# A change to a kernel

A Trainium2 kernel in raw Bass. Each change is traced through the code before it is run; then its result is given, and at the end why.

## The inputs

From the reference program:

~~~python
D_MODEL = 1024
BATCH = 1
SEQ = 1024
DEPTH = 2
DEC_BATCH = 8
DEC_SEQ = 4
PAST_LEN = 512
PAGE_SIZE = 128
N_MIXERS = 2
N_A_LAYERS = (DEPTH + 1) // 2
N_B_LAYERS = DEPTH // 2
N_HEADS = 8
HEAD_DIM = D_MODEL // N_HEADS
N_KV_HEADS = 2
GROUP = N_HEADS // N_KV_HEADS
IDX_HEADS = 8
IDX_DIM = 64
TOPK_MAX = 256
Q_BLOCK = 128
POOL_WINDOWS = (2, 4, 8, 16)
N_POOL_GROUPS = len(POOL_WINDOWS)
POOL_GROUP_DIM = D_MODEL // N_POOL_GROUPS
POOL_STATE = max(POOL_WINDOWS) - 1
D_FF = 4 * D_MODEL
RMS_EPS = 1e-6
Q_W = N_HEADS * HEAD_DIM
KV_W = N_KV_HEADS * HEAD_DIM
QI_W = IDX_HEADS * IDX_DIM
PROJ_SPLITS = (Q_W, Q_W + KV_W, Q_W + 2 * KV_W, Q_W + 2 * KV_W + QI_W, Q_W + 2 * KV_W + QI_W + IDX_DIM)
D_PROJ = Q_W + 2 * KV_W + QI_W + IDX_DIM + IDX_HEADS
kernel_name = 'dsa_pool_hybrid_step'
_drawn_inputs = setup_inputs
def setup_inputs(seed: int = 0) -> dict:
    key = jax.random.key(seed)
    ks = jax.random.split(key, 24)
    f32 = jnp.float32
    n_pages = PAST_LEN // PAGE_SIZE
    n_used = DEC_BATCH * n_pages
    n_pool = n_used + n_used // 4
    def nrm(k, shape, s):
        return jax.random.normal(k, shape, f32) * s
    page_table = jax.random.permutation(ks[6], n_pool)[:n_used].reshape(DEC_BATCH, n_pages).astype(jnp.int32)
    return {
        'x_prompt': nrm(ks[0], (BATCH, SEQ, D_MODEL), 1.0),
        'x_sample': nrm(ks[1], (DEC_BATCH, DEC_SEQ, D_MODEL), 1.0),
        'cache_k': nrm(ks[2], (N_A_LAYERS, n_pool, PAGE_SIZE, N_KV_HEADS, HEAD_DIM), 1.0),
        'cache_v': nrm(ks[3], (N_A_LAYERS, n_pool, PAGE_SIZE, N_KV_HEADS, HEAD_DIM), 1.0),
        'cache_kidx': nrm(ks[4], (N_A_LAYERS, n_pool, PAGE_SIZE, IDX_DIM), 1.0),
        'state_pool': nrm(ks[5], (N_B_LAYERS, DEC_BATCH, POOL_STATE, D_MODEL), 1.0),
        'page_table': page_table,
        'c_prompt': nrm(ks[7], (BATCH, D_MODEL), 1.0),
        'c_sample': nrm(ks[8], (DEC_BATCH, D_MODEL), 1.0),
        'norm_mix_g': 1.0 + nrm(ks[9], (DEPTH, D_MODEL), 0.05),
        'norm_ffn_g': 1.0 + nrm(ks[10], (DEPTH, D_MODEL), 0.05),
        'w_mod': nrm(ks[11], (DEPTH, D_MODEL, 6 * D_MODEL), 0.5 * D_MODEL ** -0.5),
        'b_mod': nrm(ks[12], (DEPTH, 6 * D_MODEL), 0.02),
        'dsa_w_in': nrm(ks[13], (N_A_LAYERS, D_MODEL, D_PROJ), D_MODEL ** -0.5),
        'dsa_w_o': nrm(ks[14], (N_A_LAYERS, N_HEADS * HEAD_DIM, D_MODEL), (N_HEADS * HEAD_DIM) ** -0.5),
        'pool_w': nrm(ks[15], (N_B_LAYERS, N_POOL_GROUPS, POOL_GROUP_DIM, POOL_GROUP_DIM), POOL_GROUP_DIM ** -0.5),
        'pool_scale': 1.0 + nrm(ks[16], (N_B_LAYERS, D_MODEL), 0.1),
        'w_up': nrm(ks[17], (DEPTH, D_MODEL, D_FF), D_MODEL ** -0.5),
        'w_down': nrm(ks[18], (DEPTH, D_FF, D_MODEL), D_FF ** -0.5),
        'final_norm_g': 1.0 + nrm(ks[19], (D_MODEL,), 0.05),
    }
def setup_inputs(seed=0):
    import zlib
    import numpy as np
    out = dict(_drawn_inputs(seed))
    spreads = {}
    factors = {}
    for name, (base, spread) in spreads.items():
        noise = np.random.default_rng([zlib.crc32(name.encode()), seed]).standard_normal(out[name].shape)
        drawn = base * np.exp(spread * noise) if base else spread * noise
        out[name] = __import__('jax').numpy.asarray(drawn.astype(out[name].dtype))
    for name, factor in factors.items():
        out[name] = (out[name] * factor).astype(out[name].dtype)
    return out
~~~

## The kernel

This version passes the check below. Parts that the changes do not touch are left out, as marked.

~~~python
from contextlib import ExitStack
import numpy as np
import concourse.bass as bass
from concourse import mybir
ALU = mybir.AluOpType
ACT = mybir.ActivationFunctionType
F32 = mybir.dt.float32
F32R = mybir.dt.float32r
I32 = mybir.dt.int32
D = 1024
SEQ = 1024
NB = 8
DT = 4
# ... lines 14 to 16 left out
HEADS = 8
# ... lines 18 to 21 left out
ID = 64
# ... lines 23 to 26 left out
P = 128
KT8 = D // P
NS = NB * DT
ROWS = SEQ + NS
NC = 3
CW = ROWS // NC
LASTP = SEQ - 2 * CW
TILES = SEQ // P
# ... lines 35 to 61 left out
H2 = ROWS // 2
HQ = H2 // 2
KH = KT8 // 2
GROUPS = 4 * D // (2 * P)
KBLOCKS = GROUPS // KH
I_B11, I_T3, I_T1, I_T4, I_T2, I_B22, I_B21 = range(7)
D_P1, D_P7, D_P5, D_P4, D_P6, D_P3, D_P2 = range(7)
O_B11, O_T1, O_T2, O_B22, O_T3, O_B21, O_T4 = range(7)
HI_TURN = [0, 5, 6, 1, 2, 3, 4]
# ... lines 71 to 112 left out
        past = (past_b[:, None] == new_b[None, :]) & (past_s[:, None] >= PS + 1 + new_t[None, :] - w)
# ... lines 114 to 118 left out
def hybrid_step(nc, x_prompt, x_sample, cache_k, cache_v, cache_kidx, state_pool, page_table, c_prompt, c_sample,
# ... lines 120 to 122 left out
    with ctx:
        top = [(nc.sbuf_base + 63) // 64 * 64]
        def at(name, shape, dt, offset):
            assert offset + 4 * int(np.prod(shape[1:])) <= nc.sbuf_usable_end, name
            return nc.alloc_sbuf_tensor_at(name, shape, dt, offset=offset)
# ... lines 128 to 131 left out
        def region(start):
            here = [start]
            def put(name, shape, dt=F32):
                offset = here[0]
                here[0] = (offset + 4 * int(np.prod(shape[1:])) + 31) // 32 * 32
                return at(name, shape, dt, offset)
            return put
# ... lines 139 to 164 left out
        put = region(r1)
# ... lines 166 to 175 left out
        put = region(s1)
# ... lines 177 to 186 left out
        put = region(h1 + 8 * CW * NC)
# ... lines 188 to 195 left out
        ops = x.manual_sbuf_range[1]
        put = region(xb)
        c1, c5, u2 = (put(name, [P, H2]) for name in ("c1", "c5", "u2"))
        sp7 = put("sp7", [P, 7, H2])
        b12 = put("b12", [P, H2])
        put = region(xb)
        raw_a12, raw_a22, raw_a21, raw_a11 = (put(name, [P, KH, KH * P]) for name in (
            "raw_a12", "raw_a22", "raw_a21", "raw_a11"))
        assert b12.manual_sbuf_range[1] <= raw_a11.manual_sbuf_range[0] and raw_a11.manual_sbuf_range[1] <= ops
        OPB = 4 * KH * H2
        o32 = [at(f"o32_{i}", [P, KH, H2], F32, ops + 2 * OPB * i) for i in range(7)]
        olo = [at(f"olo_{i}", [P, KH, H2], F32R, ops + 2 * OPB * i) for i in range(7)]
        ohi = [at(f"ohi_{i}", [P, KH, H2], F32R, ops + 2 * OPB * i + OPB) for i in range(7)]
        out7 = [at(f"out7_{i}", [P, KH, H2], F32, ops + OPB * (6 + i)) for i in range(7)]
# ... lines 210 to 220 stand in the diff
            return rb + 2 * WB * (i if i < 4 else i + 4 if i < 8 else 15 - i)
# ... lines 222 to 227 stand in the diff
        dhi = [at(f"dhi_{i}", [P, KH, KH * P], F32R, d_base[i] + 4 * WB) for i in range(3)]
        acc2 = at("acc2", [P, 2, H2], F32, rb)
        gated2 = at("gated2", [P, KT8, NS], F32, rb + 24 * WB)
        put = region(r1)
        yrow = put("yrow", [P, 4, D])
        put = region(x.manual_sbuf_range[0])
# ... lines 234 to 248 left out
        put = region(s1)
# ... lines 250 to 252 left out
        put = region(s1)
# ... lines 254 to 263 left out
        put = region(qi.manual_sbuf_range[0])
# ... lines 265 to 267 left out
        put = region(r1)
# ... lines 269 to 275 left out
        put = region(kts.manual_sbuf_range[0])
# ... lines 277 to 280 left out
        put = region(r1)
# ... lines 282 to 285 left out
        pair = [ctx.enter_context(nc.psum_tensor(f"pair{i}", [P, 2, 512], F32)) for i in range(4)]
# ... lines 287 to 298 left out
        def sem(name):
            return ctx.enter_context(nc.semaphore(name))
# ... lines 301 to 330 left out
        kit_t, kit_done, logit_done, srelu_done = sem("kit_t"), sem("kit_done"), sem("logit_done"), sem("srelu_done")
        wb_done, wsel_done, sscore_done, qprep = sem("wb_done"), sem("wsel_done"), sem("sscore_done"), sem("qprep")
        smask_done, mk_mm, mk_done = sem("smask_done"), sem("mk_mm"), sem("mk_done")
        kts_t, kts_done, sqk_done = sem("kts_t"), sem("kts_done"), sem("sqk_done")
        sneg_done, sexp_done, sp_done = sem("sneg_done"), sem("sexp_done"), sem("sp_done")
        spt_t, spt_done, spv_done = sem("spt_t"), sem("spt_done"), sem("spv_done")
        srows_done, sres_t = sem("srows_done"), sem("sres_t")
        lg_ready, lg_relu, lg_used = sem("lg_ready"), sem("lg_relu"), sem("lg_used")
        qk_ready, neg_done, exp_done, rec_done, prob_done = (sem(n) for n in (
            "qk_ready", "neg_done", "exp_done", "rec_done", "prob_done"))
        p_t, p_copied, pv_ready, pv_empty = sem("p_t"), sem("p_copied"), sem("pv_ready"), sem("pv_empty")
# ... lines 342 to 417 left out
        def load_unit(sp, u, dst, src, first=False):
# ... lines 419 to 436 left out
        def norm_rows(pe):
            def ready(c, k):
# ... lines 439 to 442 left out
        def products(pe, out, slot, w, cols, ks, hi, lo, c, ready=None):
# ... lines 444 to 454 left out
        def residual(dve, g, c, d, layer, gate, ps=None):
# ... lines 456 to 482 left out
        def square(act, n, d, c):
            src = x[:, d, c * CW:(c + 1) * CW]
# ... lines 485 to 540 left out
        def roots(dve, n, lo, hi):
            done = 4 * ((hi + 511) // 512) if hi <= SEQ else TILES + 1
            dve.wait_ge(root_mm, (TILES + 1) * n + done)
            return wide(3)[:, lo:hi] if hi <= SEQ else bank(5)[:, lo - SEQ:hi - SEQ]
        def sample_scaled(dve, n, layer, shift, dst):
# ... lines 546 to 548 left out
            for t in range(DT):
                src = four(ts[:])[:, :, :, t]
# ... lines 551 to 556 left out
        def scaled(dve, n, i, layer, shift):
            c, d = divmod(i, KT8)
            w = CW if c < 2 else LASTP
            root = roots(dve, n, c * CW, c * CW + w)
            return dve.scalar_tensor_tensor(out=tt[:, i % 4, 0:w], in0=x[:, d, c * CW:c * CW + w],
                                            scalar=mod[:, layer, shift + 8 + d, 0:1],
                                            in1=root, op0=ALU.mult, op1=ALU.mult)
        def shifted(act, i, layer, shift, dst):
# ... lines 565 to 601 left out
        with nc.Block() as block:
            @block.sync
            def _(sp):
# ... lines 605 to 611 left out
                def load_x(i):
                    if i >= 4:
                        sp.wait_ge(xt_ready, i - 3)
                    src = x_prompt[0, i * P:(i + 1) * P, :] if i < TILES else x_sample.rearrange("b t d -> (b t) d")
# ... lines 616 to 1114 left out
        with nc.Block() as block:
# ... lines 1116 to 1137 left out
            def _(pe):
# ... lines 1139 to 1142 left out
                def product(p):
                    u, c = U_Q + p // NC, p % NC
                    if c == 0:
                        pe.wait_ge(hi_ready, u + 1)
                        pe.wait_ge(lo_ready, u + 1)
                    if p >= 4:
                        pe.wait_ge(down_empty, G_Q + p - 3)
                    products(pe, bank(2 + p % 4)[:, 0:CW], u % 2, P, slice(0, P), [(k, k) for k in range(KT8)],
                             hhi, hlo, c).then_inc(down_ready, 1)
# ... lines 1152 to 1377 left out
        with nc.Block() as block:
# ... lines 1379 to 1456 left out
            def _(dve):
# ... lines 1458 to 1496 left out
                for G in range(2):
                    dve.wait_ge(sres_t, G + 1)
                    for h in range(HEADS):
                        g = h // GROUP
                        src = bank(6 + G)[:, g * P:(g + 1) * P].rearrange("p (b h t) -> p h b t", h=HEADS, t=DT)
# ... lines 1502 to 1620 left out
        A11, A12, A21, A22 = range(4)
        A_POS = [0, 5, 4, 6]
        per_layer = {}
        counted = {}
        def lsem(signal, used, total):
            per_layer[signal.name] = total
            counted[signal.name] = used
            return signal
        DMA = 16
        a_in = [[lsem(s, n, DMA * GROUPS // 2) for s, n in pairs] for pairs in (
# ... lines 1631 to 1643 stand in the diff
        da_in = [lsem(s, n, DMA * KBLOCKS) for s, n in (
            (xrow_in[1], 32), (xrow_in[2], 32), (xrow_in[3], 32), (pt_in, 16))]
        o_in = [lsem(s, n, DMA * len(range(i, UNITS, 3))) for i, (s, n) in enumerate((
            (kpg_in[0], 256), (kpg_in[1], 256), (qit_in, 16)))]
        d_sum = lsem(qprep, 11, 4 * KBLOCKS)
        d_whi, d_ohi, d_olo = (lsem(s, n, UNITS) for s, n in ((a_counted, 124), (q_upper, 12), (q_rest, 12)))
        d_wlo, d_mm = lsem(pchain, 18, KH * UNITS), lsem(pv_ready, 16, KH * UNITS)
        d_read, d_pre = lsem(v_counted, 93, KH * (UNITS - 1)), lsem(krow_wi, 8, 3 * KH)
        x_late_in, x_early_in = lsem(mraw1_in[1], 208, DMA), lsem(mraw1_in[2], 208, DMA)
        x_final = lsem(wsel_done, 2, 2 * KT8)
        sq2_first, sq2_ready, sq2_used = lsem(sem("sq2_first"), 0, 2), lsem(krow_done, 9, 14), lsem(sem("sq2_used"), 0, 14)
# ... lines 1655 to 1661 stand in the diff
            r = 0 if w in (A11, A21) else KH * P
# ... lines 1663 to 1669 stand in the diff
        O_LAST = [max(p for p, (d, c) in enumerate(O_TURN) if d == j % KT8 and (c == 2) == (j >= KT8)) for j in range(16)]
        O_UNIT_AT = {O_LAST[j - 2]: j for j in range(2, 16)}
        def o_bank(p):
            return bank(1 + p % 4)
        with nc.Block() as block:
# ... lines 1675 to 1709 left out
            def _(pe):
                def row_parts(c, k):
                    pe.wait_ge(vlo, KT8 * c + k + 1)
                for p, (d, c) in enumerate(O_TURN):
# ... lines 1714 to 1719 left out
                    products(pe, o_bank(p)[:, 0:CW], u % 2, P, slice(0, P), [(k, k) for k in range(KT8)],
                             hhi, hlo, c, ready=row_parts if d < 2 else None).then_inc(down_ready, 1)
                norm_tensor(pe, 1)
            @block.vector
            def _(dve):
# ... lines 1725 to 1728 left out
                for i in range(24):
# ... lines 1730 to 1732 left out
                    dve.tensor_tensor(hlo[:, k, r], qt[:, k, r], hhi[:, k, r], ALU.subtract).then_inc(vlo, 1)
# ... lines 1734 to 1736 left out
        def mlp_block(layer):
            n_in, n_out = 2 * layer + 1, 2 * layer + 2
            SHIFT, SCALE, GATE = 24, 32, 40
            LAST = GROUPS - 1
            UL = UNITS - 7
            def past(signal, n):
# ... lines 1743 to 1748 stand in the diff
                return a.rearrange("p (q c) -> p q c", q=2)
# ... lines 1750 to 1756 stand in the diff
                return (O_T1, O_T2, O_B11)[v % 3]
            def square_turn():
# ... lines 1759 to 1761 left out
            FIRSTS = [SQUARES.index((KH, h)) for h in range(2)]
            def ring_place(i):
                return i - sum(f < i for f in FIRSTS)
            with nc.Block() as block:
                @block.sync
                def _(sp):
# ... lines 1768 to 1773 stand in the diff
                        sp.wait_ge(*past(h_t, 4 * g + 1))
                        spill(g, D_P7, sp7[:, I_T3, :])
                        sp.wait_ge(*past(h_done, 4 * g + 3))
                        spill(g, D_P1, sp7[:, I_B11, :])
                        sp.wait_ge(*past(h_t, 4 * g + 2))
                        spill(g, D_P5, sp7[:, I_T1, :])
                        sp.wait_ge(*past(h_t, 4 * g + 3))
                        spill(g, D_P6, sp7[:, I_T2, :])
                    def spill_last(g):
                        sp.wait_ge(*past(h_done, 4 * g + 4))
# ... lines 1784 to 1786 left out
                    def load_ring(g, w):
                        if g > LAST:
                            return
                        free = slot_free(g, A_POS[w])
                        if free > 0:
                            sp.wait_ge(*past(u_mm, free))
                        load_up(sp, layer, g, w)
                    def load_operand(v):
                        kb, i = divmod(v, 7)
                        if v < 3:
                            sp.wait_ge(*past(u_mm, 7 * LAST + oslot(v) + 1))
# ... lines 1798 to 1800 left out
                        sp.dma_start(flat(o32[oslot(v)]), hid[v]).then_inc(o_in[v % 3], 16)
                    def load_down(kb, w, dst):
                        r = (2 * kb + (w in (A12, A22))) * KH * P
                        c = KH * P * (w in (A21, A22))
                        sp.dma_start(dst[:], w_down[layer, r:r + KH * P, c:c + KH * P].rearrange(
                            "(k p) c -> p k c", p=P)).then_inc(da_in[w], 16)
                    for d in range(2):
# ... lines 1808 to 1818 stand in the diff
                        if g == 2:
                            sp.wait_ge(*past(x_scaled, 16))
                            sp.wait_ge(*past(x_rest_st, 16 * (KT8 - 2)))
                            load_down(0, A11, raw_a11)
                        if g == LAST:
                            load_operand(0)
                            load_operand(1)
                            sp.wait_ge(*past(u_mm, 7 * LAST + O_T3 + 1))
# ... lines 1827 to 1871 left out
                @block.scalar
                def _(act):
# ... lines 1874 to 1925 stand in the diff
                        act.wait_ge(*past(u_mm, 7 * g + 7))
                        act.wait_ge(*past(sp_st[D_P2], 16 * g))
                        act.wait_ge(*past(h_t, 4 * g))
                        act.activation(two(a), dbank(3 * g), ACT.Relu).then_inc(r21_done, 1)
                        act.wait_ge(*past(r21_done, g + 1))
                        act.activation(a, a, ACT.Square).then_inc(h_done, 1)
                    def down_hi(v):
                        kb, i = divmod(v, 7)
                        src = {D_P1: raw_a11, D_P7: d32[v % 3], D_P5: raw21(kb), D_P4: raw_a22, D_P6: raw_a22,
                               D_P3: d32[v % 3], D_P2: raw_a12}[i]
                        if i in (D_P1, D_P4, D_P2):
                            act.wait_ge(*past(da_in[{D_P1: A11, D_P4: A22, D_P2: A12}[i]], 16 * (kb + 1)))
                        else:
                            act.wait_ge(*past(d_sum, 4 * kb + {D_P7: 1, D_P5: 2, D_P6: 3, D_P3: 4}[i]))
                        if v < 3:
                            act.wait_ge(*past(u_mm, 7 * LAST + (0, 3, 7)[v] if v else 7 * (LAST - 1) + 6))
                        else:
                            act.wait_ge(*past(d_mm, 4 * (v - 2)))
                        act.activation(dhi[v % 3][:], src[:], ACT.Copy).then_inc(d_whi, 1)
                    def operand_hi(v):
# ... lines 1946 to 1971 stand in the diff
                            copy5(g)
# ... lines 1973 to 1979 stand in the diff
                            operand_hi(0)
                        up_hi(g + 1, 6)
                        up_hi(g + 1, 1)
                        squared(g, 1, sp7[:, I_B22, :], r22_done)
                        up_hi(g + 1, 2)
# ... lines 1985 to 1995 left out
                    for i, (t, h) in enumerate(SQUARES):
                        src = x[:, t, h * H2:(h + 1) * H2]
                        act.wait_ge(*past(x_final, i + 1))
                        if i in FIRSTS:
                            act.wait_ge(*past(d_mm, 4 * (UNITS - 2)))
                            act.activation(acc2[:, h, :], src, ACT.Square).then_inc(sq2_first, 1)
                        else:
# ... lines 2003 to 2005 left out
                            act.activation(sq2[:, k % 4, :], src, ACT.Square).then_inc(sq2_ready, 1)
                        if n_out == 4 and (t, 1 - h) in SQUARES[:i]:
                            act.wait_ge(*past(sq2_first, 2))
                            act.wait_ge(*past(sq2_ready, ring_place(i) + 1 if i not in FIRSTS else ring_place(i)))
                            act.activation(x[:, t, :], x[:, t, :], ACT.Copy,
                                           scale=gains[:, 32 + t:33 + t]).then_inc(hf_ready, 1)
# ... lines 2012 to 2022 stand in the diff
                        src = {D_P1: raw_a11, D_P7: d32[v % 3], D_P5: raw21(kb), D_P4: raw_a22, D_P6: raw_a22,
                               D_P3: d32[v % 3], D_P2: raw_a12}[i]
                        pool.wait_ge(*past(d_whi, v + 1))
                        for mp in range(KH):
                            c = slice(mp * P, (mp + 1) * P)
                            pool.tensor_tensor(dlo[v % 3][:, :, c], src[:, :, c], dhi[v % 3][:, :, c],
                                               ALU.subtract).then_inc(d_wlo, 1)
                    for i, (t, h) in enumerate(SQUARES):
                        if i in FIRSTS:
                            continue
                        k = ring_place(i)
                        pool.wait_ge(*past(sq2_first, h + 1))
                        pool.wait_ge(*past(sq2_ready, k + 1))
                        pool.wait_ge(*past(sq2_used, k))
# ... lines 2037 to 2075 stand in the diff
                            b = 3 * g + (0, 1, 0, 1, 0, 2, 0)[pos]
                            product(pair[b % 4], rhi[s], rlo[s], ohi[pos], olo[pos], slice(0, P),
                                    pos in (0, 1, 5)).then_inc(u_mm, 1)
# ... lines 2079 to 2105 left out
                def _(dve):
                    def weight_sums(g):
                        if g > LAST:
                            return
                        def free(pos):
                            if slot_free(g, pos) > 0:
                                dve.wait_ge(*past(u_mm, slot_free(g, pos)))
                        a11, s1, s2, s4, a21, a12, a22 = (r32[ring(g, pos)][:] for pos in range(7))
                        dve.wait_ge(*past(a_in[g % 2][A21], 16 * (g // 2 + 1)))
                        dve.wait_ge(*past(a_in[g % 2][A22], 16 * (g // 2 + 1)))
                        free(1)
# ... lines 2117 to 2133 stand in the diff
                                                 scalar=mod[:, layer, SCALE + k, 0:1], in1=root, op0=ALU.mult,
                                                 op1=ALU.mult).then_inc(x_scaled, 1)
                    def samples():
                        four = lambda a: a.rearrange("p k (b t) -> p k b t", t=DT)
                        chain(dve, dve.tensor_tensor(ts2[:], x[:, :, SEQ:ROWS], roots(dve, n_in, SEQ, ROWS).unsqueeze(1)
                                                     .to_broadcast([P, KT8, NS]), ALU.mult), "v", vchain)
                        for t in range(DT):
# ... lines 2141 to 2147 stand in the diff
                                                        four(ts2[:, ks, :])[:, :, :, t],
# ... lines 2149 to 2179 stand in the diff
                        dve.wait_ge(*past(sp_st[D_P5], 16 * g))
                        dve.tensor_tensor(t1, b12[:], b11, ALU.subtract).then_inc(h_t, 1)
                        dve.wait_ge(*past(h_t, 4 * g + 2))
                        dve.wait_ge(*past(sp_st[D_P6], 16 * g))
                        dve.tensor_tensor(t2, b22, t1, ALU.subtract).then_inc(h_t, 1)
                    def hidden_last(g):
                        dve.wait_ge(*past(h_done, 4 * g + 4))
                        dve.wait_ge(*past(h_t, 4 * g + 3))
                        dve.wait_ge(*past(sp_st[D_P4], 16 * g))
                        dve.tensor_tensor(sp7[:, I_T4, :], sp7[:, I_B21, :], sp7[:, I_T2, :], ALU.subtract
                                          ).then_inc(h_t, 1)
# ... lines 2191 to 2270 left out
                    def last_p2(mp):
                        n = KH * (UL + D_P2) + mp
                        dve.wait_ge(*past(d_mm, n + 1))
                        dve.wait_ge(*past(d_pre, 3 * KH))
                        a = two(x[:, mp, 0:H2])
# ... lines 2276 to 2312 stand in the diff
                        read22(g)
                        if g == LAST:
                            operand_lo(0)
                        read11(g)
                        hidden_sums(g)
# ... lines 2318 to 2558 left out
        with nc.Block() as block:
# ... lines 2560 to 2599 left out
            def _(sp):
                for i in range(TILES + 1):
                    r = row_part(i)
                    sp.wait_ge((y_copied, y_scaled)[i % 2], i // 2 + 1)
                    dst = y_prompt[0, i * P:(i + 1) * P, :] if i < TILES else y_sample.rearrange("b t d -> (b t) d")
# ... lines 2605 to 2647 left out
~~~

## The check

Each version is built for the chip and then run in the instruction-level simulator with its race detector on. The run must end, and the outputs must be finite and agree with the reference within bounds. A version can fail by a data race, a semaphore race, a deadlock, NaN or inf, wrong values, a read of memory that it has not written, or a refusal by the build. The simulator fills memory that was never written with NaN and refuses most reads of bytes that still belong to an earlier tile. The race detector takes semaphore waits and drains, with what follows from them, as order. Queue order serves between TensorE's matmuls and transposes, except in the row-tile case below; on another engine it does not order a compute instruction's write after an earlier compute instruction's read, whatever the distance. It also counts as data races, when nothing orders them, two engines on one PSUM bank and 32-partition quadrant, reads included; two matmuls from different row tiles of one tiling mode into one bank and quadrant; and two Pool instructions in which different Q7 cores both read or both write the same 16 partitions, the cores being counted from each operand's start partition. A wait on an engine's compute instruction covers its earlier compute instructions. Most reads of SBUF or PSUM bytes last written under another tensor's name are refused, padding included.

## Change 1, to the kernel above

~~~diff
--- before.py
+++ after.py
@@ -210,11 +210,13 @@
         raw_a21_0 = at("raw_a21_0", [P, KH, KH * P], F32, ops + OPB * (6 + 3))
         sq2 = at("sq2", [P, 4, H2], F32, ops + OPB * 13)
         x12 = at("x12", [P, KH, H2], F32, ops + OPB * 13)
-        put = region(ops + OPB * 12)
+        x11 = at("x11", [P, KH, H2], F32, ops + OPB * 4)
+        x21 = at("x21", [P, KH, H2], F32, ops + OPB * 12)
+        put = region(ops + OPB * 3)
         diag2 = put("diag2", [P, TILES + 1, P])
         ts2 = put("ts2", [P, KT8, NS])
         norm2 = [put(f"norm2_{i}", [P, TILES + 1]) for i in range(4)]
-        assert norm2[3].manual_sbuf_range[1] <= ops + OPB * 13
+        assert norm2[3].manual_sbuf_range[1] <= ops + OPB * 4
         rb = ops + OPB * 14
         WB = 4 * KH * P
         def ring_base(i):
@@ -222,6 +224,7 @@
         r32 = [at(f"r32_{i}", [P, KH, P], F32, ring_base(i)) for i in range(12)]
         rlo = [at(f"rlo_{i}", [P, KH, P], F32R, ring_base(i)) for i in range(12)]
         rhi = [at(f"rhi_{i}", [P, KH, P], F32R, ring_base(i) + WB) for i in range(12)]
+        x22 = at("x22", [P, KH, H2], F32, ring_base(6))
         d_base = [rb + 8 * WB, rb, rb + 16 * WB]
         d32 = [at(f"d32_{i}", [P, KH, KH * P], F32, d_base[i]) for i in range(3)]
         dlo = [at(f"dlo_{i}", [P, KH, KH * P], F32R, d_base[i]) for i in range(3)]
@@ -1631,13 +1634,14 @@
             [(s, 32) for s in mraw_in], [(mraw1_in[0], 224), (xrow_in[0], 48), (krow_t, 9), (kts_t, 16)])]
         x_first_st, x_rest_st = lsem(vn_in, 16, 2 * DMA), lsem(vs_st, 16, (KT8 - 2) * DMA)
         x_scaled, x_shifted, x_smp = lsem(sp_done, 2, 2 * KT8), lsem(sexp_done, 2, 2 * KT8), lsem(mk_done, 2, 1)
-        x_t, x_hi, x_lo = lsem(sneg_done, 2, 4), lsem(spt_done, 4, 7), lsem(smask_done, 1, 7)
-        a_sum = lsem(rec_done, 64, 4 * GROUPS)
-        u_whi, u_wlo, u_mm = (lsem(s, n, 7 * GROUPS) for s, n in ((exp_done, 64), (prob_done, 64), (qk_ready, 64)))
-        c1_done, c5_done, u2_done = (lsem(s, n, GROUPS) for s, n in ((p_copied, 96), (srows_done, 2), (kts_done, 8)))
+        x_t, x_hi, x_lo = lsem(sneg_done, 2, 4), lsem(spt_done, 4, 14), lsem(smask_done, 1, 14)
+        a_sum = lsem(rec_done, 64, 4 * (GROUPS - 1))
+        u_whi, u_wlo = (lsem(s, n, 7 * GROUPS - 3) for s, n in ((exp_done, 64), (prob_done, 64)))
+        u_mm = lsem(qk_ready, 64, 7 * GROUPS)
+        c1_done, c5_done, u2_done = (lsem(s, n, GROUPS - 1) for s, n in ((p_copied, 96), (srows_done, 2), (kts_done, 8)))
         r12_done, r22_done, r11_done, r21_done = (lsem(s, n, GROUPS) for s, n in (
             (neg_done, 64), (pv_empty, 16), (kts1_done, 8), (kit_done, 8)))
-        h_relu, h_done, h_t = lsem(lg_relu, 80, 3 * GROUPS), lsem(srelu_done, 2, 4 * GROUPS), lsem(lg_used, 80, 4 * GROUPS)
+        h_relu, h_done, h_t = lsem(lg_relu, 80, 3 * (GROUPS - 1)), lsem(srelu_done, 2, 4 * GROUPS), lsem(lg_used, 80, 4 * GROUPS)
         sp_st = [lsem(s, n, DMA * GROUPS) for s, n in (
             (krow_st[0], 96), (krow_st[1], 64), (krow_st[2], 64), (krow_st[3], 64), (kir_in[0], 256), (kir_in[1], 256),
             (crow_in, 32))]
@@ -1655,7 +1659,7 @@
         def ring(g, pos):
             return (7 * g + pos + 4) % 12
         def slot_free(g, pos):
-            return 7 * g + pos - 11
+            return 4 if (g, pos) == (1, 5) else 7 * g + pos - 11
         def load_up(sp, layer, g, w):
             kb, j = divmod(g, KH)
             m = 2 * KH * kb + j + (KH if w in (A21, A22) else 0)
@@ -1663,7 +1667,7 @@
             sp.dma_start(r32[ring(g, A_POS[w])][:], w_up[layer, r:r + KH * P, m * P:(m + 1) * P].rearrange(
                 "(k p) c -> p k c", p=P)).then_inc(a_in[g % 2][w], 16)
         def load_first(sp, layer):
-            for w in (A11, A21, A22, A12):
+            for w in (A11, A21, A12, A22):
                 load_up(sp, layer, 0, w)
         O_TURN = ([(0, 0), (1, 0), (0, 1), (1, 1)] + [(d, c) for d in range(2, KT8) for c in range(2)]
                   + [(d, 2) for d in range(KT8)])
@@ -1743,6 +1747,9 @@
                 return signal, counted[signal.name] + layer * per_layer[signal.name] + n
             xs = nc.dram_tensor(f"x_spill{layer}", [P, KT8, ROWS], F32, kind="Internal").ap()
             hid = nc.dram_tensor(f"hid_spill{layer}", [UNITS, P, KH * H2], F32, kind="Internal").ap()
+            FIRST_POS = [A_POS[w] for w in (A11, A21, A12, A22)]
+            SCALED = ((0, 0, x11), (0, KH, x21), (1, 0, x12), (1, KH, x22))
+            XS_T1, XS_T2, XS_T3, XS_T4 = 11, 12, 13, 14
             def dbank(i):
                 return pair[i % 4][:, :, 0:HQ]
             def two(a):
@@ -1750,7 +1757,9 @@
             def flat(a):
                 return a.rearrange("p k c -> p (k c)")
             def hi_count(g, pos):
-                return 7 * g + HI_TURN.index(pos) + 1
+                return FIRST_POS.index(pos) + 1 if g == 0 else 7 * g - 3 + HI_TURN.index(pos) + 1
+            def lo_count(g, pos):
+                return FIRST_POS.index(pos) + 1 if g == 0 else 7 * g - 3 + pos + 1
             def raw21(kb):
                 return raw_a21_0 if kb == 0 else raw_a21
             def oslot(v):
@@ -1768,6 +1777,21 @@
                     def spill(g, i, src):
                         kb, j = divmod(g, KH)
                         sp.dma_start(hid[7 * kb + i, :, j * H2:(j + 1) * H2], src).then_inc(sp_st[i], 16)
+                    def spill_first():
+                        sp.wait_ge(*past(h_done, 4))
+                        spill(0, D_P3, sp7[:, I_B22, :])
+                        spill(0, D_P1, sp7[:, I_B11, :])
+                        spill(0, D_P2, sp7[:, I_B21, :])
+                        sp.wait_ge(*past(x_t, 4))
+                        load_ring(2, A11)
+                        sp.wait_ge(*past(h_t, 1))
+                        spill(0, D_P7, sp7[:, I_T3, :])
+                        sp.wait_ge(*past(h_t, 2))
+                        spill(0, D_P5, sp7[:, I_T1, :])
+                        sp.wait_ge(*past(h_t, 3))
+                        spill(0, D_P6, sp7[:, I_T2, :])
+                        sp.wait_ge(*past(h_t, 4))
+                        spill(0, D_P4, sp7[:, I_T4, :])
                     def spill_blocks(g):
                         sp.wait_ge(*past(h_done, 4 * g + 2))
                         spill(g, D_P3, sp7[:, I_B22, :])
@@ -1808,11 +1832,16 @@
                         sp.dma_start(xs[:, d, :], x[:, d, :]).then_inc(x_first_st, 16)
                     load_ring(1, A11)
                     load_ring(1, A21)
+                    load_up(sp, layer, 1, A22)
                     for d in range(2, KT8):
                         sp.dma_start(xs[:, d, :], x[:, d, :]).then_inc(x_rest_st, 16)
                     for g in range(GROUPS):
                         load_ring(g + 1, A12)
-                        if g:
+                        if g == 0:
+                            spill_first()
+                            load_ring(2, A21)
+                            continue
+                        if g > 1:
                             spill_last(g - 1)
                         load_ring(g + 1, A22)
                         load_ring(g + 2, A11)
@@ -1874,52 +1903,53 @@
                     def up_hi(g, pos):
                         if g > LAST:
                             return
-                        if pos in A_POS and pos != 4:
+                        if g == 0 or (pos in A_POS and pos != 4):
                             act.wait_ge(*past(a_in[g % 2][A_POS.index(pos)], 16 * (g // 2 + 1)))
                         else:
-                            act.wait_ge(*past(a_sum, 4 * g + (None, 1, 2, 3, 4)[pos]))
+                            act.wait_ge(*past(a_sum, 4 * (g - 1) + (None, 1, 2, 3, 4)[pos]))
                         act.activation(rhi[ring(g, pos)][:], r32[ring(g, pos)][:], ACT.Copy).then_inc(u_whi, 1)
                     def shift(i):
-                        half, k = ((0, 0), (1, 0), (1, 4), (0, 4))[i // 4]
+                        half, k, dst = SCALED[i // 4]
                         k += i % 4
-                        dst = (o32[O_B11], x12, o32[O_B22], o32[O_B21])[i // 4]
                         a = dst[:, i % 4, 0:(H2 if half == 0 else SEQ - H2)]
                         act.wait_ge(*past(x_scaled, i + 1))
                         act.activation(a, a, ACT.Identity, bias=mod[:, layer, SHIFT + k, 0:1]).then_inc(x_shifted, 1)
-                    def x_upper(pos):
-                        if pos == O_B11:
-                            act.wait_ge(*past(x_shifted, 4))
-                        elif pos == O_B22:
-                            act.wait_ge(*past(x_shifted, 12))
-                            act.wait_ge(*past(x_smp, 1))
-                        elif pos == O_B21:
-                            act.wait_ge(*past(x_shifted, 16))
-                        else:
-                            act.wait_ge(*past(x_t, {O_T1: 1, O_T2: 2, O_T3: 4, O_T4: 4}[pos]))
-                        act.activation(ohi[pos][:], o32[pos][:], ACT.Copy).then_inc(x_hi, 1)
+                    def tile_upper(i):
+                        act.wait_ge(*past(x_shifted, i + 1))
+                        act.activation(ohi[(O_B11, O_B21)[i // 4]][:, i % 4, :], SCALED[i // 4][2][:, i % 4, :],
+                                       ACT.Copy).then_inc(x_hi, 1)
+                    def x_upper(pos, src, shifted, sums):
+                        act.wait_ge(*past(x_smp, 1))
+                        act.wait_ge(*past(x_shifted, shifted))
+                        if sums:
+                            act.wait_ge(*past(x_t, sums))
+                        act.activation(ohi[pos][:], src[:], ACT.Copy).then_inc(x_hi, 1)
+                    def first_squared(a, bank, mm, done):
+                        act.wait_ge(*past(u_mm, mm))
+                        act.wait_ge(*past(x_smp, 1))
+                        act.wait_ge(*past(x_first_st, 32))
+                        act.activation(two(a), dbank(bank), ACT.Relu).then_inc(done, 1)
+                        act.wait_ge(*past(done, 1))
+                        act.activation(a, a, ACT.Square).then_inc(h_done, 1)
                     def copy1(g):
                         act.wait_ge(*past(u_mm, 7 * g + 1))
-                        if g:
+                        if g > 1:
                             act.wait_ge(*past(r11_done, g))
-                        else:
-                            act.wait_ge(*past(x_scaled, 8))
-                            act.wait_ge(*past(x_smp, 1))
-                            act.wait_ge(*past(x_first_st, 32))
                         act.activation(two(c1[:]), dbank(3 * g), ACT.Copy).then_inc(c1_done, 1)
                     def copy5(g):
                         act.wait_ge(*past(u_mm, 7 * g + 2))
-                        if g:
+                        if g > 1:
                             act.wait_ge(*past(r22_done, g))
                         act.activation(two(c5[:]), dbank(3 * g + 1), ACT.Copy).then_inc(c5_done, 1)
                     def copy_u2(g):
                         act.wait_ge(*past(u_mm, 7 * g + 3))
-                        if g:
+                        if g > 1:
                             act.wait_ge(*past(r12_done, g))
                         act.activation(two(u2[:]), dbank(3 * g), ACT.Copy).then_inc(u2_done, 1)
                     def squared(g, n, a, done):
                         act.wait_ge(*past(done, g + 1))
                         act.activation(a, a, ACT.Relu).then_inc(h_relu, 1)
-                        act.wait_ge(*past(h_relu, 3 * g + n + 1))
+                        act.wait_ge(*past(h_relu, 3 * (g - 1) + n + 1))
                         act.activation(a, a, ACT.Square).then_inc(h_done, 1)
                     def last_squared(g):
                         a = sp7[:, I_B21, :]
@@ -1946,26 +1976,35 @@
                         act.wait_ge(*past(o_in[v % 3], 16 * (v // 3 + 1)))
                         act.activation(ohi[oslot(v)][:], o32[oslot(v)][:], ACT.Copy).then_inc(d_ohi, 1)
                     norm_root(act, n_in)
-                    for pos in HI_TURN:
+                    for pos in FIRST_POS:
                         up_hi(0, pos)
                     for i in range(8):
                         shift(i)
-                    x_upper(O_B11)
+                        tile_upper(i)
                     for i in range(8, 12):
                         shift(i)
-                    x_upper(O_T1)
-                    copy1(0)
+                    x_upper(O_T3, x12, 12, 0)
+                    first_squared(sp7[:, I_B11, :], 0, 2, r11_done)
                     for i in range(12, 16):
                         shift(i)
-                    x_upper(O_T2)
-                    x_upper(O_B22)
-                    copy5(0)
-                    x_upper(O_T3)
-                    x_upper(O_B21)
-                    x_upper(O_T4)
-                    copy_u2(0)
-                    for g in range(GROUPS):
-                        if g:
+                    x_upper(O_B22, x22, 16, 0)
+                    act.wait_ge(*past(x_rest_st, 16 * (KT8 - 2)))
+                    first_squared(sp7[:, I_B21, :], 1, 3, r21_done)
+                    for pos in HI_TURN[0:3]:
+                        up_hi(1, pos)
+                    first_squared(b12[:], 2, 6, r12_done)
+                    for pos in HI_TURN[3:7]:
+                        up_hi(1, pos)
+                    x_upper(O_T1, o32[O_T1], 16, 1)
+                    first_squared(sp7[:, I_B22, :], 0, 7, r22_done)
+                    x_upper(O_T2, o32[O_T2], 16, 2)
+                    copy1(1)
+                    copy5(1)
+                    x_upper(O_T3, o32[O_T3], 16, 4)
+                    x_upper(O_T4, o32[O_T4], 16, 4)
+                    copy_u2(1)
+                    for g in range(1, GROUPS):
+                        if g > 1:
                             copy1(g)
                             if g == LAST:
                                 down_hi(0)
@@ -1973,7 +2012,7 @@
                             up_hi(g + 1, 0)
                             copy_u2(g)
                         else:
-                            up_hi(1, 0)
+                            up_hi(2, 0)
                         up_hi(g + 1, 5)
                         squared(g, 0, b12[:], r12_done)
                         if g == LAST:
@@ -2012,11 +2051,11 @@
                 @block.gpsimd
                 def _(pool):
                     for g in range(GROUPS):
-                        for pos in range(7):
+                        for pos in (range(7) if g else FIRST_POS):
                             s = ring(g, pos)
                             pool.wait_ge(*past(u_whi, hi_count(g, pos)))
-                            if pos == 0:
-                                pool.wait_ge(*past(a_sum, 4 * g + 4))
+                            if pos == 0 and g:
+                                pool.wait_ge(*past(a_sum, 4 * g))
                             pool.tensor_tensor(rlo[s][:], r32[s][:], rhi[s][:], ALU.subtract).then_inc(u_wlo, 1)
                     for v in range(UNITS):
                         kb, i = divmod(v, 7)
@@ -2037,39 +2076,59 @@
                         pool.tensor_tensor(acc2[:, h, :], acc2[:, h, :], sq2[:, k % 4, :], ALU.add).then_inc(sq2_used, 1)
                 @block.tensor
                 def _(pe):
-                    def product(out, w_hi, w_lo, b_hi, b_lo, c, fresh):
+                    def product(out, w_hi, w_lo, b_hi, b_lo, c, fresh, ready=None):
                         for q in range(2):
                             for k in range(KH):
+                                if ready is not None and q == 0:
+                                    pe.wait_ge(*past(x_hi, ready + k))
+                                    pe.wait_ge(*past(x_lo, ready + k))
                                 for w, b in ((w_hi, b_hi), (w_hi, b_lo), (w_lo, b_hi)):
                                     last = pe.matmul(out[:, q, 0:HQ], w[:, k, c], b[:, k, q * HQ:(q + 1) * HQ],
                                                      start=(fresh and k == 0 and w is w_hi and b is b_hi),
                                                      stop=(k == KH - 1 and w is w_lo), skip_group_check=True)
                         return last
                     norm_spread(pe, n_in)
-                    for g in range(GROUPS):
+                    for w, pos, to, fresh in ((A11, O_B11, 0, True), (A21, O_B11, 1, True), (A12, O_B21, 0, False),
+                                              (A22, O_B21, 1, False), (A11, O_T3, 2, True), (A21, O_T3, 0, True),
+                                              (A12, O_B22, 2, False), (A22, O_B22, 0, False)):
+                        s = ring(0, A_POS[w])
+                        pe.wait_ge(*past(u_whi, hi_count(0, A_POS[w])))
+                        pe.wait_ge(*past(u_wlo, lo_count(0, A_POS[w])))
+                        if (w, pos) == (A21, O_T3):
+                            pe.wait_ge(*past(r11_done, 1))
+                        if pos in (O_T3, O_B22):
+                            pe.wait_ge(*past(x_hi, 9 + (pos == O_B22)))
+                            pe.wait_ge(*past(x_lo, 9 + (pos == O_B22)))
+                        ins = product(pair[to], rhi[s], rlo[s], ohi[pos], olo[pos], slice(0, P), fresh,
+                                      {O_B11: 1, O_B21: 5, O_T3: None, O_B22: None}[pos])
+                        if (w, pos) != (A11, O_B11):
+                            ins.then_inc(u_mm, 1)
+                    for g in range(1, GROUPS):
                         for pos in range(7):
                             pe.wait_ge(*past(u_whi, hi_count(g, pos)))
-                            pe.wait_ge(*past(u_wlo, 7 * g + pos + 1))
-                            if g == 0:
-                                pe.wait_ge(*past(x_hi, pos + 1))
-                                pe.wait_ge(*past(x_lo, pos + 1))
-                            if pos == 0 and g == 1:
+                            pe.wait_ge(*past(u_wlo, lo_count(g, pos)))
+                            if g == 1 and pos in (O_T1, O_T2, O_T3, O_T4):
+                                at_least = {O_T1: XS_T1, O_T2: XS_T2, O_T3: XS_T3, O_T4: XS_T4}[pos]
+                                pe.wait_ge(*past(x_hi, at_least))
+                                pe.wait_ge(*past(x_lo, at_least))
+                            if g == 1 and pos == 0:
                                 pe.wait_ge(*past(x_scaled, 16))
+                            if g == 1 and pos == 1:
+                                pe.wait_ge(*past(r22_done, 1))
+                            if g == 2 and pos == 0:
+                                pe.wait_ge(*past(r12_done, 1))
                             if pos == 0 and g >= 2:
                                 pe.wait_ge(*past(r11_done, g - 1))
                             if pos == 1 and g >= 1:
                                 pe.wait_ge(*past(r21_done, g))
                             if pos == 2:
-                                pe.wait_ge(*past(c1_done, g + 1))
+                                pe.wait_ge(*past(c1_done, g))
                             if pos == 3:
-                                pe.wait_ge(*past(c5_done, g + 1))
+                                pe.wait_ge(*past(c5_done, g))
                             if pos == 4:
-                                pe.wait_ge(*past(u2_done, g + 1))
+                                pe.wait_ge(*past(u2_done, g))
                             if pos == 5:
-                                if g == 0:
-                                    pe.wait_ge(*past(x_smp, 1))
-                                else:
-                                    pe.wait_ge(*past(r12_done, g))
+                                pe.wait_ge(*past(r12_done, g))
                             if pos == 6:
                                 pe.wait_ge(*past(r22_done, g + 1))
                             s = ring(g, pos)
@@ -2117,17 +2176,16 @@
                         dve.tensor_tensor(s1, a21, a22, ALU.add).then_inc(a_sum, 1)
                         dve.wait_ge(*past(a_in[g % 2][A11], 16 * (g // 2 + 1)))
                         free(2)
-                        dve.wait_ge(*past(a_sum, 4 * g + 1))
+                        dve.wait_ge(*past(a_sum, 4 * (g - 1) + 1))
                         dve.tensor_tensor(s2, s1, a11, ALU.subtract).then_inc(a_sum, 1)
                         dve.wait_ge(*past(a_in[g % 2][A12], 16 * (g // 2 + 1)))
                         free(3)
-                        dve.wait_ge(*past(a_sum, 4 * g + 2))
+                        dve.wait_ge(*past(a_sum, 4 * (g - 1) + 2))
                         dve.tensor_tensor(s4, a12, s2, ALU.subtract).then_inc(a_sum, 1)
                         dve.tensor_tensor(a21, a11, a21, ALU.subtract).then_inc(a_sum, 1)
                     def scaled(i):
-                        half, k = ((0, 0), (1, 0), (1, 4), (0, 4))[i // 4]
+                        half, k, dst = SCALED[i // 4]
                         k += i % 4
-                        dst = (o32[O_B11], x12, o32[O_B22], o32[O_B21])[i // 4]
                         lo, hi = (0, H2) if half == 0 else (H2, SEQ)
                         root = roots(dve, n_in, lo, hi)
                         dve.scalar_tensor_tensor(out=dst[:, i % 4, 0:hi - lo], in0=x[:, k, lo:hi],
@@ -2141,7 +2199,7 @@
                             src = four(ts2[:])[:, :, :, t]
                             ins = dve.tensor_tensor(src, src, mod[:, layer, SCALE:SCALE + 8, 1:9], ALU.mult)
                         chain(dve, ins, "v", vchain)
-                        for half, dst in enumerate((x12, o32[O_B22])):
+                        for half, dst in enumerate((x12, x22)):
                             ks = slice(KH * half, KH * half + KH)
                             for t in range(DT):
                                 ins = dve.tensor_tensor(four(dst[:, :, SEQ - H2:H2])[:, :, :, t],
@@ -2149,31 +2207,35 @@
                                                         mod[:, layer, SHIFT + KH * half:SHIFT + KH * half + KH, 1:9],
                                                         ALU.add)
                         ins.then_inc(x_smp, 1)
-                    def x_lower(pos):
-                        dve.wait_ge(*past(x_hi, pos + 1))
-                        dve.tensor_tensor(olo[pos][:], o32[pos][:], ohi[pos][:], ALU.subtract).then_inc(x_lo, 1)
+                    def tile_lower(i):
+                        pos = (O_B11, O_B21)[i // 4]
+                        dve.wait_ge(*past(x_hi, i + 1))
+                        dve.tensor_tensor(olo[pos][:, i % 4, :], SCALED[i // 4][2][:, i % 4, :], ohi[pos][:, i % 4, :],
+                                          ALU.subtract).then_inc(x_lo, 1)
+                    def x_lower(pos, src, ready):
+                        dve.wait_ge(*past(x_hi, ready))
+                        dve.tensor_tensor(olo[pos][:], src[:], ohi[pos][:], ALU.subtract).then_inc(x_lo, 1)
                     def x_sum(dst, a, b):
                         dve.tensor_tensor(dst[:], a[:], b[:], ALU.subtract).then_inc(x_t, 1)
                     def read12(g):
                         dve.wait_ge(*past(u_mm, 7 * g + 4))
-                        dve.wait_ge(*past(u2_done, g + 1))
-                        if g == 0:
-                            dve.wait_ge(*past(x_rest_st, 16 * (KT8 - 2)))
+                        dve.wait_ge(*past(u2_done, g))
                         dve.tensor_tensor(two(b12[:]), dbank(3 * g + 1), two(u2[:]), ALU.add).then_inc(r12_done, 1)
                     def read22(g):
                         dve.wait_ge(*past(u_mm, 7 * g + 5))
-                        dve.wait_ge(*past(c5_done, g + 1))
+                        dve.wait_ge(*past(c5_done, g))
                         dve.wait_ge(*past(sp_st[D_P3], 16 * g))
                         dve.tensor_tensor(two(sp7[:, I_B22, :]), dbank(3 * g), two(c5[:]), ALU.add).then_inc(r22_done, 1)
                     def read11(g):
                         dve.wait_ge(*past(u_mm, 7 * g + 6))
-                        dve.wait_ge(*past(c1_done, g + 1))
+                        dve.wait_ge(*past(c1_done, g))
                         dve.wait_ge(*past(sp_st[D_P1], 16 * g))
                         dve.tensor_tensor(two(sp7[:, I_B11, :]), dbank(3 * g + 2), two(c1[:]), ALU.add
                                           ).then_inc(r11_done, 1)
                     def hidden_sums(g):
                         b11, t3, t1, t4, t2, b22, b21 = (sp7[:, i, :] for i in range(7))
-                        dve.wait_ge(*past(h_done, 4 * g + 2))
+                        if g:
+                            dve.wait_ge(*past(h_done, 4 * g + 2))
                         dve.wait_ge(*past(sp_st[D_P7], 16 * g))
                         dve.tensor_tensor(t3, b22, b12[:], ALU.subtract).then_inc(h_t, 1)
                         dve.wait_ge(*past(h_done, 4 * g + 3))
@@ -2276,37 +2338,43 @@
                         dve.scalar_tensor_tensor(out=a, in0=dbank(n), scalar=gate(mp), in1=a, op0=ALU.mult,
                                                  op1=ALU.add).then_inc(x_final, 1)
                     norm_diagonals(dve, n_in)
-                    weight_sums(0)
-                    for i in range(8):
+                    for i in range(4):
                         scaled(i)
+                    for i in range(4):
+                        tile_lower(i)
+                        scaled(4 + i)
+                    for i in range(4):
+                        scaled(8 + i)
+                        tile_lower(4 + i)
                     samples()
-                    dve.wait_ge(*past(x_shifted, 8))
-                    dve.wait_ge(*past(x_smp, 1))
-                    x_sum(o32[O_T1], x12, o32[O_B11])
-                    x_lower(O_B11)
-                    for i in range(8, 12):
-                        scaled(i)
-                    dve.wait_ge(*past(x_shifted, 12))
-                    dve.wait_ge(*past(x_t, 1))
-                    x_sum(o32[O_T2], o32[O_B22], o32[O_T1])
-                    x_lower(O_T1)
+                    x_lower(O_T3, x12, 9)
                     for i in range(12, 16):
                         scaled(i)
+                    x_lower(O_B22, x22, 10)
+                    weight_sums(1)
                     dve.wait_ge(*past(x_shifted, 16))
+                    dve.wait_ge(*past(x_smp, 1))
+                    x_sum(o32[O_T1], x12, x11)
+                    dve.wait_ge(*past(x_t, 1))
+                    x_sum(o32[O_T2], x22, o32[O_T1])
+                    x_lower(O_T1, o32[O_T1], XS_T1)
                     dve.wait_ge(*past(x_t, 2))
-                    x_sum(o32[O_T4], o32[O_B21], o32[O_T2])
-                    x_lower(O_T2)
-                    x_sum(o32[O_T3], o32[O_B22], x12)
-                    x_lower(O_B22)
-                    x_lower(O_T3)
-                    x_lower(O_B21)
-                    read12(0)
-                    x_lower(O_T4)
-                    read22(0)
-                    weight_sums(1)
-                    read11(0)
+                    x_sum(o32[O_T4], x21, o32[O_T2])
+                    x_lower(O_T2, o32[O_T2], XS_T2)
+                    dve.wait_ge(*past(u_mm, 5))
+                    x_sum(o32[O_T3], x22, x12)
+                    x_lower(O_T3, o32[O_T3], XS_T3)
+                    x_lower(O_T4, o32[O_T4], XS_T4)
+                    dve.wait_ge(*past(x_rest_st, 16 * (KT8 - 2)))
+                    dve.wait_ge(*past(h_done, 4))
                     hidden_sums(0)
-                    for g in range(1, GROUPS):
+                    hidden_last(0)
+                    read12(1)
+                    read22(1)
+                    weight_sums(2)
+                    read11(1)
+                    hidden_sums(1)
+                    for g in range(2, GROUPS):
                         hidden_last(g - 1)
                         read12(g)
                         weight_sums(g + 1)
~~~

### Trace

1. The hunks, in order.
   - x11, x21 and x22 are new names. diag2, ts2 and norm2 move to `ops + OPB*3`.
   - x_hi and x_lo now total 14. a_sum, u_whi, u_wlo, c1/c5/u2_done and h_relu shrink.
   - slot_free(1,5) becomes 4, and load_first takes A12 before A22.
   - FIRST_POS, SCALED, XS_T* and lo_count are new, and hi_count returns a new count.
   - SP gets spill_first and an early A22 load for group 1.
   - ACT gets tile_upper, x_upper with a source, and first_squared, in a new order.
   - Pool's group 0 runs four positions.
   - PE's group 0 runs eight plain products, and the waits of later groups shift.
   - DVE drops weight_sums(0), the group 0 reads and the old order of x.

2. Places. OPB = 4·4·528 = 8448 B, called a slot from ops. o32/olo[i] is slot 2i and ohi[i] is slot 2i+1. x11 is slot 4 (T2's o32), x21 slot 12 (T4's o32), x12 slot 13 (ohi[T4]). The diagonals take 4608 + 1024 + 4·64 = 5888 B of slot 3 (ohi[T1]), below 8448. WB = 2048. x22 starts at rb+20·WB and ends at rb+24·WB+256, so it covers rings 6 and 7 and 256 B of gated2. gated2 reaches +1024, so x22 adds no space. gated2's uses are in left-out lines.

3. Is x22 clear of the loaded weights? ring(g,pos) = (7g+pos+4)%12. Group 0 loads rings 4, 9, 8, 10, at 16–18, 12–14, 14–16 and 10–12 WB. Group 1 uses rings 11, 0, 1, 2, 3, 4, 5, and ring 5 is 18–20 WB. None touches 20 WB or more. Group 2 A11 is ring 6: SP does `wait_ge(*past(x_t, 4))` first. x_t 4 is the last x_sum, and the DVE passed x_hi 10 before it, so ACT's reads of x22 are covered. weight_sums(2) writes ring 7 after waiting for A21 of group 2, a DMA issued after that same SP wait. Ordered.

4. Ring reuse. PE's group 0 gives: (A11,B11) no count, (A21,B11) 1, (A12,B21) 2, (A22,B21) 3, (A11,T3) 4, (A21,T3) 5, (A12,B22) 6, (A22,B22) 7. Ring 4 goes to (1,5) at 4, after A11's last use. Ring 8 goes to (2,2) at 5 (A21), ring 9 to (2,3) at 6 (A12), ring 10 to (2,4) at 7 (A22). Each bound is exact. The unguarded A22 load goes to ring 5, which group 0 no longer uses.

5. Values. SCALED makes x11 and x21 the two contraction halves of columns 0–527, and x12 and x22 those of the rest. Pair 0 gets A11·x11 + A12·x21 and pair 1 A21·x11 + A22·x21. Pair 2 gets A11·x12 + A12·x22, then pair 0 A21·x12 + A22·x22. first_squared reads banks 0, 1, 2, 0 at counts 2, 3, 6, 7. These are B11, B21, B12, B22. The x sums T1 = x12−x11, T2 = x22−T1, T4 = x21−T2, T3 = x22−x12 are the old ones.

6. PSUM. The second start in pair 0 waits for r11_done 1. Pair 2 holds bank(5), read by samples(): PE waits x_lo 9, which the DVE raises after samples(). Group 1 uses pairs 3,0,3,0,3,1,3. Pair 3 waits for x_scaled 16, pair 0 for r22_done 1, and pair 1 for r21_done 1 at pos 1. Group 2 enters pair 2 after r12_done 1, pair 3 after r21_done 2 and pair 0 at pos 5 after r12_done 2. Group 3 enters pair 1 after r11_done 2. No gap.

7. Counts. Group 0 raises u_whi and u_wlo to 4, so group 1 starts at 7−3+1 = 5, and the total is 109 = 7·16−3. Weight sums run for 15 groups, 60. x_hi is 8 tiles, then 9, 10, 11, 12, 13, 14, and the DVE gives x_lo in the same order. r11, r12 and r22_done are raised by ACT once and then by DVE. Can those increments mix? read12(1) follows h_done 4, and read11(1) and read22(1) follow it on the DVE, so ACT's ones come first.

8. In-place operands. T2's sum overwrites x11 after `past(x_t, 1)`, which covers the earlier DVE reads; x_shifted 16 covers ACT's. T4's sum writes over its own input x21. T3's sum overwrites olo[T3] after u_mm 5, the last product that reads it. ACT's ohi[T3] and ohi[T4] follow x_t 4, hence also that wait and every read of x12. ohi[T1] follows x_t 1, after all roots and ts2 were consumed.

9. A suspicion: x_sum(T2) reads o32[T1], then x_lower(T1) writes olo[T1] there, and x_hi 11 follows only x_t 1. No printed wait orders this pair; T2 with x_sum(T4) is alike. x_lower reads the same whole tile itself before writing. The removed text had exactly this pair, `x_sum(o32[O_T2], ...)` then `x_lower(O_T1)` under x_t 1, in a version known to pass. The diff thus creates no new exposure, though no wait closes it.

10. x is overlaid. B11 of sp7 lies in x tile 1 (bytes 6336–8448). first_squared waits x_first_st 32 and x_smp, after scaled 0–11. B21 and B22 lie in tile 4 and b12 in tile 5: ACT has passed x_scaled 16 and `past(x_rest_st, 16 * (KT8 - 2))`. The DVE repeats that wait before hidden_sums(0).

11. Hidden blocks. The DVE waits h_done 4, so b12 and B22 are squared. hidden_last(0) waits h_t 3, so read12(1) may overwrite b12. read22(1) and read11(1) wait for the spills. last_squared(1) waits h_t 4 and its spill. spill_first writes all seven sources under the old indices, and spill_last(0) is skipped by `if g > 1`.

12. Can it hang? weight_sums(1) needs A12 of group 1, which SP loads at u_mm 4. That needs x_hi 9 and x_lo 9 only, both earlier. ACT's up_hi(1,5) needs the same load. x_lower(T3) needs x_hi 13, behind copy5(1) at u_mm 9. That product needs x_lo 11, r22_done 1, r21_done 1 and Pool's weights after a_sum 4, all issued earlier. copy_u2(1) needs u_mm 10, with x_lo 12 and c1_done 1. up_hi(2,0) needs SP past h_done 4 and x_t 4. weight_sums(2) needs A21 (u_mm 7, h_t 4) and A22 (u_mm 9). No cycle.

13. Weighing. The hi/lo copies and subtracts stay in SBUF, and PSUM reads are by ACT or DVE into SBUF. The riskiest new access is x22 over rings 6 and 7, closed by SP's wait on x_t 4. Left over are unseen end-of-block waits that might use the shrunken counters, and the tolerated pair of step 9. The forecast is a pass.

Verdict before the run: it passes the check (chance of passing: 77 in 100).

### Result

The version passed the check. It also gave the right result on a Trainium2 chip.

## Why change 1 passed

A near version failed with a data race:

~~~text
RaceCondition: Single-core race (core 0)
READ(r32_8_158) without proper synchronization with prior op WRITE(r32_8_158) that updates mraw_in2 to 48, but this READ only waited on mraw_in2 >= 32. The prior op is SDMA packets on HWDGE queue of SP (qSPDynamicHW) engines 0,1,2,3,4,5,6,7,8,9,10,11,12,13,14,15 (#188 on engine 0).
Prior Instruction I-9047 :  SP DMACopy out=[dt.float32@r32_8_158_set:[[512, 128], [128, 4], [1, 128]]] in=[dt.float32@in_w_up_dram_set+512:[[4096, 128], [524288, 4], [1, 128]]] queue=qSPDynamicHW mode=Copy oob_is_err=True cce_op=AluOpType.bypass single_packet=False ant_dge_precooked=True  update:S[mraw_in2]+=16
[cut]
~~~

From that version to this one:

~~~diff
--- before.py
+++ after.py
@@ -1904,5 +1904,5 @@
                         if g > LAST:
                             return
-                        if pos in A_POS and pos != 4:
+                        if g == 0 or (pos in A_POS and pos != 4):
                             act.wait_ge(*past(a_in[g % 2][A_POS.index(pos)], 16 * (g // 2 + 1)))
                         else:
~~~

The place where this could most easily break is the split of A21 in group 0. In later groups position 4 holds a difference, a11 − a21, so `up_hi` waits on `a_sum` there. This change removes `weight_sums(0)`, and position 4 now holds A21 as the DMA delivered it. The rebased `a_sum` index becomes 4·(0−1)+4 = 0 past the base, a wait already met. `if g == 0 or (pos in A_POS and pos != 4):` sends this case to the wait on `a_in[0][A21]`, at 16.

The near version lacks `g == 0 or`. Its message fits. ring(0,4) = (0+4+4)%12 = 8, so the tile is `r32_8`. The source offset 512 is m = 4 times 128 columns, A21 of group 0. `mraw_in[2]` starts at 32, and this DMA raises it to 48, while the read had waited only for 32. The part of the message shown does not print the reading instruction. It is likely the ACT copy into `rhi`. Pool's subtraction follows through `u_whi`, so it depends on the same wait.

In the kernel before the change, `weight_sums(0)` waited for the A21 load and `a_sum` 4 then released ACT. The deciding rule is that a read of DMA-written bytes needs that DMA's completion known, here by its full completion count. It comes from the message and from the Trainium skill's DMA page.

The trace in hindsight. The forecast was right. Steps 3 to 8 and 12 carried it: overlays, ring bounds, counts and progress recount correctly. The deciding wait was never tested, though. Step 1 does not list the new `g == 0` branch of `up_hi`, and step 7 counts `a_sum` as 60 without asking what group 0's position 4 now waits on. The open doubt of step 9, the DVE pairs `x_sum` then `x_lower` on T1 and T2, drew no report from the checker in this run. That alone settles nothing about the chip. The end-of-block waits of step 13 are in left-out lines, and the run met no fault there.

To carry over. When a change drops the computation that used to stand between a load and its reader for the first trip, check each reader's wait at that trip. An index such as 4·(g−1)+4 falls to zero at g = 0 and no longer covers the DMA.
